# A change to a kernel

A Trainium2 kernel in raw Bass. Each change is traced through the code before it is run; then its result is given, and at the end why.

## The inputs

From the reference program:

~~~python
D_MODEL = 2048
BATCH = 1
SEQ = 256
DEPTH = 1
DEC_BATCH = 8
DEC_SEQ = 1
PAST_LEN = 2048
PAGE_SIZE = 128
N_MEM = 256
CHUNK = 128
GMLP_GROUPS = 6
GMLP_GROUP_DIM = 128
GMLP_WIDTH = GMLP_GROUPS * GMLP_GROUP_DIM
POOL_WINDOWS = (2, 4, 8, 16)
POOL_GROUPS = len(POOL_WINDOWS)
POOL_GROUP_DIM = 192
POOL_WIDTH = POOL_GROUPS * POOL_GROUP_DIM
POOL_STATE = max(POOL_WINDOWS) - 1
XA_HEADS = 4
XA_HEAD_DIM = 128
XA_WIDTH = XA_HEADS * XA_HEAD_DIM
N_BRANCHES = 3
IN_WIDTH = 2 * GMLP_WIDTH + POOL_WIDTH + XA_WIDTH + N_BRANCHES * D_MODEL
SPLITS = (GMLP_WIDTH, 2 * GMLP_WIDTH, 2 * GMLP_WIDTH + POOL_WIDTH,
          2 * GMLP_WIDTH + POOL_WIDTH + XA_WIDTH)
N_EXPERT_GROUPS = 4
EXPERTS_PER_GROUP = 8
N_EXPERTS = N_EXPERT_GROUPS * EXPERTS_PER_GROUP
TOP_K = 2
D_EXPERT = 512
EPS = 1e-6
kernel_name = "hybrid_gmlp_pool_memxattn_hmoe_step"
_drawn_inputs = setup_inputs
def setup_inputs(seed: int = 0) -> dict:
    key = jax.random.key(seed)
    ks = iter(jax.random.split(key, 48))
    f32 = jnp.float32
    def nrm(shape, scale):
        return jax.random.normal(next(ks), shape, f32) * scale
    def gain(shape):
        return 1.0 + 0.05 * jax.random.normal(next(ks), shape, f32)
    G, E = N_EXPERT_GROUPS, EXPERTS_PER_GROUP
    return {
        "x_prompt": nrm((BATCH, SEQ, D_MODEL), 1.0),
        "x_sample": nrm((DEC_BATCH, DEC_SEQ, D_MODEL), 1.0),
        "mem_prompt": nrm((BATCH, N_MEM, D_MODEL), 1.0),
        "cache_mem_k": nrm((DEPTH, DEC_BATCH, N_MEM, XA_HEADS, XA_HEAD_DIM), 1.0),
        "cache_mem_v": nrm((DEPTH, DEC_BATCH, N_MEM, XA_HEADS, XA_HEAD_DIM), 1.0),
        "state_pool": nrm((DEPTH, DEC_BATCH, POOL_STATE, POOL_WIDTH), 1.0),
        "g_mix": gain((DEPTH, D_MODEL)),
        "w_in": nrm((DEPTH, D_MODEL, IN_WIDTH), D_MODEL ** -0.5),
        "ln_v_g": gain((DEPTH, GMLP_WIDTH)),
        "ln_v_b": nrm((DEPTH, GMLP_WIDTH), 0.02),
        "w_s": nrm((DEPTH, GMLP_GROUPS, CHUNK, CHUNK), CHUNK ** -0.5),
        "b_s": gain((DEPTH, GMLP_GROUPS, CHUNK)),
        "w_pool": nrm((DEPTH, POOL_GROUPS, POOL_GROUP_DIM, POOL_GROUP_DIM), POOL_GROUP_DIM ** -0.5),
        "pool_scale": gain((DEPTH, POOL_WIDTH)),
        "g_mem": gain((DEPTH, D_MODEL)),
        "w_mkv": nrm((DEPTH, D_MODEL, 2 * XA_WIDTH), D_MODEL ** -0.5),
        "w_br_a": nrm((DEPTH, GMLP_WIDTH, D_MODEL), GMLP_WIDTH ** -0.5),
        "w_br_b": nrm((DEPTH, POOL_WIDTH, D_MODEL), POOL_WIDTH ** -0.5),
        "w_br_c": nrm((DEPTH, XA_WIDTH, D_MODEL), XA_WIDTH ** -0.5),
        "w_o": nrm((DEPTH, D_MODEL, D_MODEL), D_MODEL ** -0.5),
        "g_ffn": gain((DEPTH, D_MODEL)),
        "w_rg": nrm((DEPTH, D_MODEL, G), D_MODEL ** -0.5),
        "b_rg": nrm((DEPTH, G), 0.01),
        "w_re": nrm((DEPTH, G, D_MODEL, E), D_MODEL ** -0.5),
        "b_re": nrm((DEPTH, G, E), 0.01),
        "w_gate": nrm((DEPTH, G, E, D_MODEL, D_EXPERT), D_MODEL ** -0.5),
        "w_up": nrm((DEPTH, G, E, D_MODEL, D_EXPERT), D_MODEL ** -0.5),
        "w_down": nrm((DEPTH, G, E, D_EXPERT, D_MODEL), D_EXPERT ** -0.5),
        "g_final": gain((D_MODEL,)),
    }
def setup_inputs(seed=0):
    import zlib
    import numpy as np
    out = dict(_drawn_inputs(seed))
    spreads = {}
    factors = {'ln_v_b': 2.935, 'b_re': 8.39}
    for name, (base, spread) in spreads.items():
        noise = np.random.default_rng([zlib.crc32(name.encode()), seed]).standard_normal(out[name].shape)
        drawn = base * np.exp(spread * noise) if base else spread * noise
        out[name] = __import__('jax').numpy.asarray(drawn.astype(out[name].dtype))
    for name, factor in factors.items():
        out[name] = (out[name] * factor).astype(out[name].dtype)
    return out
~~~

## The kernel

This version passes the check below. Parts that the changes do not touch are left out, as marked.

~~~python
import concourse.bass as bass
from concourse import mybir
from contextlib import ExitStack
F32 = mybir.dt.float32
F32R = mybir.dt.float32r
I32 = mybir.dt.int32
ALU = mybir.AluOpType
ACT = mybir.ActivationFunctionType
AX = mybir.AxisListType
P = 128
D = 2048
KT = D // P
TP, TS = 256, 8
T = TP + TS
TILES = ((0, P), (P, P), (TP, TS))
NM = 256
NH, DH = 4, 128
GG = 6
BW = GG * P
PG = 192
WINDOWS = (2, 4, 8, 16)
NST = 15
PAD = 16
NG, NE = 4, 8
NX = NG * NE
DE = 512
EPS = 1e-6
SCALE = float(DH) ** -0.5
CAP = 32
EPR = 4
ROUNDS = NX // EPR
CHUNK = 4096
CC = CHUNK // KT
FAR = 10000.0
N_MKV, N_Z, N_GRP = 8, 22, 8
N_OUT = N_Z + 8 * N_GRP
N_UNIT = N_MKV + N_OUT + KT
PIECES = 2
Z_COLS = (768, 1024, 1280, 2304, 2560, 1536, 1792, 2048, 0, 256, 512)
GATE_COL = 2816
Z_V, Z_Q, Z_P, Z_U, Z_G = 8, 14, 18, 24, 30
Z_O = Z_G + 6 * N_GRP
Z_END = Z_O + 16
EARLY = (2, 3, 1, 9, 4)
CPR = 24
CREDIT = 8
PAIRS = CPR // 2
PAIR_SLOT = [4, 3, 0, 1, 2] * 2 + [0, 1]
HIGH_FIRST = (True, False, False, False, True)
SINGLES = 10
STAGED = 6
FIRST_PLACE = {c: c for c in range(6)} | {c: c - 1 for c in range(7, 11)} | {c: c - 11 for c in range(11, 21)} | {21: 4, 22: 5, 23: 6}
# ... lines 53 to 58 stand in the diff
    _n += count
    return _n - count
A_R = _span(1)
A_VR = _span(2)
A_RM = _span(1)
A_VN = _span(6)
A_SC, A_HO = [0] * NH, [0] * NH
A_SC[0] = _span(1)
A_SC[1] = _span(1)
A_SS = _span(1)
A_HO[0] = _span(1)
A_ST = _span(1)
A_SC[2] = _span(1)
A_HO[1] = _span(1)
A_SC[3] = _span(1)
A_SO = _span(1)
A_HO[2] = _span(1)
A_OT = _span(1)
A_HO[3] = _span(1)
A_MX = _span(5)
A_PL = _span(6)
A_O = _span(KT)
A_LT = _span(1)
A_POS = _span(1)
A_E = _n
AUX, TURN = 5, 4
JPR = 22
BR_PARTS = ((12, 16), (0, 6), (6, 12))
JOB_LATE, JOB_PW, JOB_H, JOB_NEXT, JOB_S = 8, 11, 12, 13, (14, 17, 20)
S0, G0 = 32, 64
ACC = ((0, P, 0, P), (0, P, P, P), (S0, S0 + TS, TP - S0, S0 + TS))
HRING = 4
LG = 36
POOL_IN = ((0, 1), (0, 1, 2), (1, 2), (3, 4), (3, 4, 5), (4, 5))
N_PB = sum(len(ks) for ks in POOL_IN)
def branch_kernel(nc, io, outs):
    (x_prompt, x_sample, x_cols, mem_prompt, mem_cols, k_cols, cache_v, state_cols, gain_cols, dense_units, ln_v_g, ln_v_b,
     w_s_cols, b_s, pool_blocks, router_cols, b_rg, b_re, expert_chunks, g_final) = io
    (y_prompt, y_sample, new_k, new_v, new_st_p, new_st_s, new_gv) = outs
    ctx = ExitStack()
    with ctx:
        def sb(name, n, dt=F32):
            return ctx.enter_context(nc.sbuf_tensor(name, [P, n], dt))
        def sem(name):
            return ctx.enter_context(nc.semaphore(name))
        arena = -(-nc.sbuf_base // 32) * 32
        ring = sb("ring", 4 * CHUNK + P)
        x_all = sb("x_all", 3 * D)
        trunk = sb("trunk", 3 * KT * T)
        side = sb("side", 17424 + CHUNK)
        ident = sb("ident", P)
        small = sb("small", 304)
        npass_i = sb("npass_i", 1, I32)
        bank = [ctx.enter_context(nc.psum_tensor(f"bank{i}", [P, 512], F32)) for i in range(8)]
        def view(t, at, *dims):
            n = 1
            for d in dims:
                n *= d
            v = t[:, at:at + n]
            if len(dims) == 1:
                return v
            names = "abc"[:len(dims)]
            pat = f"p ({' '.join(names)}) -> p {' '.join(names)}"
            return v.rearrange(pat, **dict(zip(names, dims)))
        x = view(x_all, 0, 3, D)
        brT = view(trunk, KT * T, KT, T)
        memT = view(trunk, 2 * KT * T, KT, NM)
        xT = view(x_all, 0, KT, T)
        x_rows = view(trunk, 0, 2, D)
        mem_rows = view(trunk, 2 * KT * T, 2, D)
        mem_squares = view(trunk, KT * T + 2 * BW, D)
# ... lines 130 to 133 left out
        at = 0
        xs_rows, squares = view(side, 0, D), view(side, D, D)
# ... lines 136 to 143 left out
        at = 4096
# ... lines 145 to 185 left out
        TRUNK0 = 4 * CHUNK + P + 3 * D
# ... lines 187 to 200 left out
        pair = [view(ring, 0, 2 * CHUNK), view(ring, UNIT0, 2 * CHUNK), view(trunk, 0, 2 * CHUNK),
                view(side, 4096, 2 * CHUNK), view(side, 12544, 2 * CHUNK)]
        def place(c):
            s = PAIR_SLOT[c // 2]
            return s, ((c % 2 == 1) != HIGH_FIRST[s]) * CHUNK
        stage = view(trunk, 2 * CHUNK, CHUNK)
        def words(c, n0, n1, first):
# ... lines 208 to 210 left out
            return pair[s][:, at + n0:at + n1]
# ... lines 212 to 214 left out
        hs, h = view(side, 2048, 512), view(side, 2048, 4, P)
        hT = view(side, 3072, 4, P)
        PwT = view(side, 3784, T)
        at = 2048
# ... lines 219 to 254 left out
        at = 12288
# ... lines 256 to 263 left out
        at = 12544 + 2 * CHUNK
# ... lines 265 to 274 left out
        acc2 = view(trunk, 2 * CHUNK, 2, D)
        xgT = view(side, 0, KT, P)
        P01 = trunk[:, CHUNK + 3 * D + KT * P:].rearrange("p (t e c) -> p t e c", t=3, e=EPR)
        P01f = view(trunk, CHUNK + 3 * D + KT * P, 3, P)
        g_row = x_all[G0:G0 + 1, 2 * D:3 * D]
        g_sb = view(side, 2 * P, 1536)
        hrow = x_all.rearrange("p (t j c) -> p t j c", t=3, j=KT)
        def acc(t, c0, c1):
            return acc2[:, t, c0:c1] if t < 2 else x[S0:S0 + TS, 2, c0:c1]
# ... lines 284 to 287 left out
        one_d, ss_part, slot_rms = view(small, 230, 1), view(small, 231, 3), view(small, 234, 1)
        ssm, ssx, ssh = view(small, 60, 2), view(small, 62, 3), view(small, 65, 3)
        ssk = view(small, 136, 3, KT)
        eps_col, ssf, ss_most = view(small, 244, 1), view(small, 245, 3), view(small, 248, 3)
        ssh4 = view(small, 259, 3, 4)
# ... lines 293 to 302 left out
        full = [sem(f"pair{i}_full") for i in range(5)]
        second_in, last_in = [sem(f"second{q}_in") for q in range(PAIRS - 1)], sem("last_in")
# ... lines 305 to 313 left out
        aux_ready, aux_done = sem("aux_ready"), sem("aux_done")
# ... lines 315 to 336 left out
        e_used, p_ready, p_step, silu_done, h_ready, y_ready = (
            sem("e_used"), sem("p_ready"), sem("p_step"), sem("silu_done"), sem("h_ready"), sem("y_ready"))
        sq_done, f_var, f_sqrt, f_rms = sem("sq_done"), sem("f_var"), sem("f_sqrt"), sem("f_rms")
# ... lines 340 to 349 left out
        def pair_fills(q):
            return sum(16 for k in range(q + 1) if PAIR_SLOT[k] == PAIR_SLOT[q])
        def round_fills(q):
            return sum(16 for k in range(PAIRS) if PAIR_SLOT[k] == PAIR_SLOT[q])
        units_v = dense_units.rearrange("m p n -> p m n")
        chunk_v = expert_chunks.rearrange("r c p n -> p c r n")
        pair_v = expert_chunks.rearrange("r (q t) p n -> r q (t p n)", t=2).rearrange("r q (p m) -> p q r m", p=P)
# ... lines 357 to 361 left out
        def _(sp):
# ... lines 363 to 440 left out
            with sp.Fori(0, N_GRP - 1) as g:
                for u in range(2, 10):
                    sp.wait_ge(*lo_after(N_Z + u - 2, g))
                    if u == 6:
                        sp.sem_inc(sp_step, 1)
                    unit_load(sp, bass.ds(g * 8 + (N_MKV + N_Z + u), 1), u % 2)
            def residual(k):
                sp.dma_start(hcol[:, k % HRING:k % HRING + 2, :], x_cols[:, k:k + 2, :]).then_inc(xcol_in[k // 2 % 2], 16)
            def words_of(c, n0, n1, round_of, signal, first=False):
                at = place(c)[1]
                src = chunk_v[:, c, round_of, n0:n1] if c // 2 == PAIRS - 1 else pair_v[:, c // 2, round_of, at + n0:at + n1]
                sp.dma_start(words(c, n0, n1, first).rearrange("p (o n) -> p o n", o=1), src).then_inc(signal, 16)
            def one_load(c, round_of, first=False):
                words_of(c, 0, CHUNK, round_of, second_in[c // 2] if c % 2 else full[PAIR_SLOT[c // 2]], first)
            def first_load(c):
                if c % 2 == 0 and pair_fills(c // 2) > 16:
                    sp.wait_ge(full[PAIR_SLOT[c // 2]], pair_fills(c // 2) - 16)
                if c < CPR - 1:
# ... lines 459 to 462 left out
            def pair_load(q, round_of):
                s = PAIR_SLOT[q]
                if q < PAIRS - 1:
                    sp.sem_inc(second_in[q], 16)
                    sp.dma_start(pair[s].rearrange("p (o n) -> p o n", o=1), pair_v[:, q, round_of, :]).then_inc(full[s], 16)
                else:
                    one_load(2 * q, round_of)
                    words_of(2 * q + 1, 0, CHUNK // 2, round_of, last_in)
                    words_of(2 * q + 1, CHUNK // 2, CHUNK, round_of, half_full)
            for n in range(N_OUT - 6, N_OUT + 16):
                next_unit(N_MKV + n)
                if n == N_OUT - 6:
                    sp.wait_ge(aux_done, A_PL + 6)
                    sp.dma_start(wr, router_cols).then_inc(router_in, 16)
                    sp.dma_start(lgb[:, 0:NG], row(b_rg[0], P)).then_inc(router_in, 16)
                    sp.dma_start(lgb[:, NG:36], row(b_re[0].rearrange("g e -> (g e)"), P)).then_inc(router_in, 16)
                    first_load(0)
                if n == N_OUT - 4:
                    residual(0)
                    residual(2)
                if n >= N_OUT:
                    k = n - N_OUT
                    if k == 3:
                        sp.wait_ge(merged, 2 + 2 * N_GRP)
                    if k >= 6 and k % 2 == 0:
                        sp.wait_ge(aux_ready, A_O + k - 4)
                        sp.wait_ge(lg_ready, k // 2 - 2)
                        residual(k - 2)
                    if k == 2:
                        sp.wait_ge(x_zero, 1)
                        sp.dma_start(g_row, g_final.rearrange("(o n) -> o n", o=1)).then_inc(gfin_in, 16)
                    if 3 <= k < 3 + 2 * len(EARLY) and k % 2:
                        first_load(EARLY[k // 2 - 1])
            sp.wait_ge(aux_ready, A_O + KT - 4)
            sp.wait_ge(lg_ready, KT // 2 - 2)
            residual(KT - 2)
            for half, signal in ((0, half0_full), (1, second_in[2])):
                sp.wait_ge(*lo_after(N_OUT + 14 + half))
                words_of(5, half * (CHUNK // 2), (half + 1) * (CHUNK // 2), slice(0, 1), signal, True)
            sp.wait_ge(z_ready, Z_END - 1)
            first_load(7)
            sp.wait_ge(z_ready, Z_END)
            for c in (STAGED, 8, 10):
                first_load(c)
            sp.wait_ge(rows_last, 1)
            sp.dma_start(x[S0:S0 + TS, 2, :], x[0:TS, 2, :]).then_inc(acc2_in, 16)
            sp.wait_ge(np_ready, 1)
            npass = sp.value_load(npass_i[0:1, 0:1], min_val=1, max_val=9)
            def pair_after(q, p, base, of_round):
                if p is not None:
                    sp.wait_ge(e_used, base + (p + 1))
                pair_load(q, of_round)
            def ones_after(q, p, base, of_round):
                for i in range(2):
                    if p is not None:
                        sp.wait_ge(e_used, base + (p + i))
                    one_load(2 * q + i, of_round)
            def first_after(c, p):
                sp.wait_ge(e_used, CREDIT + (p + 1))
                first_load(c)
            for c in range(11, 21):
                first_after(c, c - 11 if c < 17 else c - 10)
            for c in (21, 22, 23):
                first_after(c, c - 6)
            for q, p in ((0, 12), (1, 14), (4, 20), (2, 22), (3, 23)):
                pair_after(q, p, CREDIT, slice(1, 2))
            with sp.Fori(0, npass) as k:
# ... lines 530 to 538 stand in the diff
                for q in range(LAST_PAIR + 1, PAIRS - 1):
                    ones_after(q, FREED_BY[q], last, slice(ROUNDS - 1, ROUNDS))
                pair_after(11, FREED_BY[11], last, slice(ROUNDS - 1, ROUNDS))
                with sp.If(k < npass - 1):
                    for q in range(5):
                        ones_after(q, AHEAD[q], last, slice(0, 1))
                    base = (k + 1) * (ROUNDS * CPR) + CREDIT
                    for q in range(5, 10):
                        ones_after(q, FREED_BY[q], base, slice(0, 1))
                    pair_after(10, FREED_BY[10], base, slice(0, 1))
                    for q in (0, 1):
                        pair_after(q, AHEAD[q], base, slice(1, 2))
                    pair_after(11, FREED_BY[11], base, slice(0, 1))
                    for q in (2, 3, 4):
                        pair_after(q, AHEAD[q], base, slice(1, 2))
                sp.nop()
            for i in range(4):
                t, cols = i // 2, slice(i % 2 * 1024, (i % 2 + 1) * 1024)
                sp.wait_ge(y_final, i + 1)
                if i == 3:
                    sp.wait_ge(ya_final, 1)
                sp.dma_start(y_prompt[0, t * P:(t + 1) * P, cols], acc2[:, t, cols]).then_inc(y_out, 16)
            sp.wait_ge(y_final, 5)
            sp.wait_ge(ya_final, 2)
            sp.dma_start(y_sample[:, 0, :], acc(2, 0, D)).then_inc(y_out, 16)
            sp.wait_ge(y_out, 80)
        @block.gpsimd
        def _(pool):
            nc.gpsimd.memset(ident[:, :], 0.0).then_inc(pool_chain, 1)
            pool.wait_ge(pool_chain, 1)
            nc.gpsimd.affine_select(out=ident[:, :], in_=ident[:, :], compare_op=ALU.not_equal, fill=1.0, base=0,
                                    pattern=[[-1, P]], channel_multiplier=1).then_inc(id_ok, 1)
            nc.gpsimd.memset(ones_0, 1.0).then_inc(ones_ok, 1)
            nc.gpsimd.memset(spread_g, 0.0).then_inc(spread_ok, 1)
            pool.wait_ge(spread_ok, 1)
            nc.gpsimd.memset(spread_g[G0:G0 + 1, :], 1.0).then_inc(spread_ok, 1)
            pool.wait_ge(spread_ok, 2)
            pool.wait_ge(z_ready, N_MKV)
            nc.gpsimd.memset(ppad_flat, 0.0).then_inc(zero_ok, 1)
            nc.gpsimd.memset(qpad_flat, 0.0).then_inc(zero_ok, 1)
            nc.gpsimd.iota(rc, pattern=[[0, 4], [1, 16]], base=1, channel_multiplier=0,
                           allow_small_or_imprecise_dtypes=True).then_inc(rc_ok, 1)
            pool.wait_ge(const_in, 32)
            nc.gpsimd.affine_select(out=wsT, in_=wsT, compare_op=ALU.is_ge, fill=0.0, base=0,
                                    pattern=[[0, GG], [1, P]], channel_multiplier=-1).then_inc(wsT_ok, 1)
            pool.wait_ge(aux_ready, A_SO + 1)
            nc.gpsimd.memset(x[:, 2, :], 0.0).then_inc(x_zero, 1)
            pool.wait_ge(router_in, 48)
            nc.gpsimd.tensor_tensor(wr, wr, gffnr.unsqueeze(2).to_broadcast([P, KT, 36]), ALU.mult).then_inc(wr_ok, 1)
            pool.wait_ge(br_ready, 2 * N_GRP)
            pool.wait_ge(merged, 2 + 2 * N_GRP)
            nc.gpsimd.memset(lgT, 0.0).then_inc(lt_ok, 1)
            nc.gpsimd.tensor_tensor(fold, ident[:, 0:LG], ident[:, 64:64 + LG], ALU.add).then_inc(lt_ok, 1)
            nc.gpsimd.memset(shift[0:TS, 0:S0], 0.0).then_inc(shift_ok, 1)
            nc.gpsimd.tensor_copy(shift[0:TS, S0:S0 + TS], ident[0:TS, 0:TS]).then_inc(shift_ok, 1)
            nc.gpsimd.memset(comb, 0.0).then_inc(tri_ok, 1)
            nc.gpsimd.memset(sel4, 0.0).then_inc(tri_ok, 1)
            nc.gpsimd.iota(cut2, pattern=[[1, NE]], base=2 - (NE - 1), channel_multiplier=0,
                           allow_small_or_imprecise_dtypes=True).then_inc(tri_ok, 1)
            nc.gpsimd.iota(cut1, pattern=[[1, NE]], base=1 - (NE - 1), channel_multiplier=0,
                           allow_small_or_imprecise_dtypes=True).then_inc(tri_ok, 1)
            nc.gpsimd.iota(cidx, pattern=[[1, CAP]], base=0, channel_multiplier=0,
                           allow_small_or_imprecise_dtypes=True).then_inc(tri_ok, 1)
            nc.gpsimd.iota(rev, pattern=[[-1, NE]], base=NE, channel_multiplier=0,
                           allow_small_or_imprecise_dtypes=True).then_inc(tri_ok, 1)
            nc.gpsimd.iota(thr, pattern=[[CAP, 9]], base=0, channel_multiplier=0,
                           allow_small_or_imprecise_dtypes=True).then_inc(tri_ok, 1)
# ... lines 606 to 609 left out
            nc.gpsimd.memset(PwT, 0.0).then_inc(y_ready, 1)
# ... lines 611 to 614 left out
        def _(act):
# ... lines 616 to 624 left out
            def hi_piece(b, p):
                js = slice(p * KT // PIECES, (p + 1) * KT // PIECES)
                nc.scalar.activation(w_hi[b][:, js, :], raw[b][:, js, :], ACT.Copy).then_inc(hi_done, 1)
# ... lines 628 to 634 left out
            def mem_high(q):
                act.wait_ge(mem_in[q], 16)
                for j in range(4 * q, 4 * q + 4):
                    nc.scalar.activation(mem_hi[:, j, :], memT[:, j, :], ACT.Copy, scale=gmemc[:, j:j + 1]).then_inc(mem_hi_done, 1)
            def take_kv(n):
                next_hi(n)
                if n < NH:
                    nc.scalar.activation(kT[:, n, :], take_z(n)[:, 0:NM], ACT.Copy).then_inc(z_done, 1)
                else:
                    act.sem_inc(z_done, 1)
            def row_sums(rows, n, i, out=squares):
                link(nc.scalar.activation(out[0:n, :], rows, ACT.Square, accum_out=ss_all[0:n, i:i + 1]))
            def xn_high(q):
                act.wait_ge(xn_done, q + 1)
                js = slice(4 * q, 4 * q + 4)
                nc.scalar.activation(xn_hi[:, js, :], xT[:, js, :], ACT.Copy).then_inc(xn_hi_done, 1)
            act.wait_ge(ss_zero, 3)
            nc.scalar.activation(small[:, 228:229], eps_col, ACT.Sqrt)
# ... lines 653 to 671 left out
            nc.scalar.activation(rx, ssx, ACT.Sqrt, scale=1.0 / D, bias=eps_col).then_inc(x_sqrt, 1)
# ... lines 673 to 682 left out
            def row_squares(k):
                act.wait_ge(aux_ready, A_O + k + 1)
                ps = bank[2 + (A_O + k + TURN) % AUX]
                for t, (_, n) in enumerate(TILES):
                    nc.scalar.activation(sq_rows[0:n, t, :], ps[0:n, t * P:(t + 1) * P], ACT.Square, scale=D ** -0.5,
                                         accum_out=ssk[0:n, t, k:k + 1]).then_inc(sq_blk, 1)
            def exp_head(hd):
# ... lines 690 to 693 left out
                for t in range(2):
                    ins = nc.scalar.activation(Pp[hd % 2][t],
                                               ps[:, t * NM:(t + 1) * NM], ACT.Exp, bias=negm[:, hd, t:t + 1],
                                               scale=SCALE, accum_out=rs[:, hd, t:t + 1])
# ... lines 698 to 700 left out
            def exp_sample():
                act.wait_ge(negm_ready, 3)
                nc.scalar.activation(Ps, bank[2 + (A_SS + TURN) % AUX][:, 0:NM], ACT.Exp, bias=snegm,
                                     scale=SCALE, accum_out=srs).then_inc(exp_done, 1)
            def probs_columns(hd):
# ... lines 706 to 708 left out
                nc.scalar.activation(PpT_flat[hd % 2], bank[7][:, :], ACT.Copy).then_inc(ht_done, 1)
# ... lines 710 to 712 left out
            def take_q(n):
                next_hi(n)
                nc.scalar.activation(qT[:, n - Z_Q, :], take_z(n)[:, 0:T], ACT.Copy).then_inc(z_done, 1)
            def take_p(n):
                next_hi(n)
                nc.scalar.activation(pT[:, n - Z_P, PAD:PAD + T], take_z(n)[:, 0:T], ACT.Copy).then_inc(z_done, 1)
# ... lines 719 to 730 left out
            nc.scalar.activation(rm, ssm, ACT.Sqrt, scale=1.0 / D, bias=eps_col).then_inc(mem_sqrt, 1)
# ... lines 732 to 736 left out
            exp_head(0)
            exp_head(1)
            take_p(Z_P + 1)
            exp_sample()
            take_p(Z_P + 2)
            probs_columns(0)
            take_p(Z_P + 3)
            probs_columns(1)
            exp_head(2)
            take_p(Z_P + 4)
            exp_head(3)
            act.wait_ge(ln_var, 1)
            nc.scalar.activation(lvar, lvar, ACT.Sqrt).then_inc(ln_sqrt, 1)
            take_p(Z_P + 5)
            probs_columns(2)
            take_u(Z_U)
            probs_columns(3)
            for n in range(Z_U + 1, Z_G):
                take_u(n)
            act.wait_ge(aux_done, A_MX + 5)
            act.wait_ge(gv_out, 16)
            def gate_unit(g, u):
                used = (z_ready, g * 6 + (Z_G + u + 1)) if u < 6 else (br_ready, g * 2 + (u - 5))
                split_hi(u % 2, raw_count(N_Z + u + 2, g), used)
                if u < 2:
                    act.wait_ge(merged, g * 2 + (u + 1))
                if u < 6:
                    nc.scalar.activation(sg[:, u % 2, u // 2, :], bank[u % 2][:, 0:T], ACT.Sigmoid).then_inc(z_done, 1)
            def branch_high(i):
                j0, j1 = BR_PARTS[i]
                nc.scalar.activation(br_hi[:, j0:j1, :], brT[:, j0:j1, :], ACT.Copy).then_inc(br_hi_done, 1)
            for u in range(8):
                gate_unit(0, u)
                if u == 1:
                    act.wait_ge(aux_done, A_PL + 6)
                    act.wait_ge(kv_out, 48)
                    act.wait_ge(st_out, 32)
                if 1 <= u < 4:
                    branch_high(u - 1)
            with act.Fori(1, N_GRP) as g:
                for u in range(8):
                    gate_unit(g, u)
            nc.scalar.activation(rm, rm, ACT.Sqrt)
            for k in range(KT):
                if k + 2 < KT:
                    split_hi(k % 2, raw_count(N_OUT + k + 2), (z_ready, Z_O + k + 1))
                if k < KT - 1:
                    row_squares(k)
            act.wait_ge(lg_ready, KT // 2)
            act.wait_ge(lt_ok, 1)
            nc.scalar.activation(lgT[64:64 + LG, :], bank[7][64:64 + LG, 0:T], ACT.Copy).then_inc(lgt_ready, 1)
            act.wait_ge(h_var, 1)
            nc.scalar.activation(rh, ssh, ACT.Sqrt, bias=eps_col).then_inc(h_sqrt, 1)
            act.wait_ge(aux_ready, A_O + KT)
            ps = bank[2 + (A_O + KT - 1 + TURN) % AUX]
            act.wait_ge(x_zero, 1)
            nc.scalar.activation(x[0:TS, 2, D - P:D], ps[0:TS, 2 * P:3 * P], ACT.Copy)
            nc.scalar.activation(x[:, 0:2, D - P:D], ps[:, 0:2 * P].rearrange("p (t c) -> p t c", t=2),
                                 ACT.Copy).then_inc(rows_last, 1)
            act.wait_ge(lg_exp_in, 1)
            nc.scalar.activation(r4[0], r4[0], ACT.Exp).then_inc(lg_exp, 1)
            act.wait_ge(z_ready, Z_END)
            act.wait_ge(lg_exp_in, 2)
            nc.scalar.activation(r1[5], r1[5], ACT.Exp).then_inc(lg_exp, 1)
            act.wait_ge(e_used, CREDIT + STAGED + 1)
            for t in range(2):
# ... lines 803 to 828 stand in the diff
                nc.scalar.activation(y[p0:p1, 0, :], bank[2 + t][p0:p1, :], ACT.Square, scale=D ** -0.5,
                                     accum_out=ssf[p0:p1, t:t + 1]).then_inc(fin_sq, 1)
                act.wait_ge(fin_sq, t + 1)
                nc.scalar.activation(rx[p0:p1, t:t + 1], ssf[p0:p1, t:t + 1], ACT.Sqrt,
                                     bias=ss_most[p0:p1, t:t + 1]).then_inc(f_sqrt, 1)
            act.wait_ge(f_rms, 2)
            nc.scalar.activation(acc2[:, 1, 1024:1536], acc2[:, 1, 1024:1536], ACT.Copy, scale=rx[:, 1:2]).then_inc(ya_final, 1)
            act.wait_ge(f_rms, 3)
            nc.scalar.activation(acc(2, 0, 1536), acc(2, 0, 1536), ACT.Copy, scale=rx[S0:S0 + TS, 2:3]).then_inc(ya_final, 1)
        @block.vector
        def _(dve):
            chain = [0]
            def link(ins):
                chain[0] += 1
                ins.then_inc(dve_chain, 1)
                dve.wait_ge(dve_chain, chain[0])
            def take(job):
                dve.wait_ge(aux_ready, job + 1)
                return bank[2 + (job + TURN) % AUX]
            V = nc.vector
            nc.vector.memset(small[:, 60:68], 1.0).then_inc(ss_zero, 1)
            V.memset(pT[:, :, 0:PAD], 0.0).then_inc(pad_ok, 1)
            V.memset(small[:, 259:271], 1.0).then_inc(ss_zero, 1)
            V.memset(one_d, 1.0 / D).then_inc(pad_ok, 1)
            V.memset(eps_col, EPS).then_inc(ss_zero, 1)
            V.memset(small[:, 288:296], 1.0).then_inc(sq_done, 1)
            V.memset(rx, 1.0).then_inc(merged, 2)
            V.memset(rm, 1.0).then_inc(e_used, CREDIT)
            def split_lo(n, g=0, pieces=range(PIECES)):
                for p in pieces:
                    js = slice(p * KT // PIECES, (p + 1) * KT // PIECES)
                    dve.wait_ge(hi_done, g * (8 * PIECES) + (PIECES * (N_MKV + n) + p + 1))
                    V.tensor_tensor(w_lo[n % 2][:, js, :], raw[n % 2][:, js, :], w_hi[n % 2][:, js, :],
                                    ALU.subtract).then_inc(lo_done, 1)
            def mem_low(q):
                for j in range(4 * q, 4 * q + 4):
                    dve.wait_ge(mem_hi_done, j + 1)
                    V.scalar_tensor_tensor(out=mem_lo[:, j, :], in0=memT[:, j, :], scalar=gmemc[:, j:j + 1],
                                           in1=mem_hi[:, j, :], op0=ALU.mult, op1=ALU.subtract).then_inc(mem_ready, 1)
            def root_diag(root, i0, i1):
                link(V.reciprocal(r_all[:, i0:i1], r_all[:, i0:i1]))
                dve.wait_ge(id_ok, 1)
                for i in range(i0, i1):
                    V.tensor_scalar(diag[:, i, :], ident[:, :], r_all[:, i:i + 1], None, ALU.mult).then_inc(dg0_ready, 1)
            def xn_scale(q):
                ps = take(A_R)
                for j in range(4 * q, 4 * q + 4):
                    ins = V.scalar_tensor_tensor(out=xT[:, j, :], in0=xT[:, j, :], scalar=gmixc[:, j:j + 1],
                                                 in1=ps[:, 0:T], op0=ALU.mult, op1=ALU.mult)
                    if j == KT - 1:
                        ins.then_inc(aux_done, 1)
                        dve.wait_ge(aux_done, A_R + 1)
                        ins = dve.nop()
                ins.then_inc(xn_done, 1)
            def xn_low(q):
                dve.wait_ge(xn_hi_done, q + 1)
                js = slice(4 * q, 4 * q + 4)
                V.tensor_tensor(xn_lo[:, js, :], xT[:, js, :], xn_hi[:, js, :], ALU.subtract).then_inc(xn_ready, 1)
            split_lo(-8, pieces=(0,))
            dve.wait_ge(gcol_in, 16)
            mem_low(0)
            mem_low(1)
            split_lo(-8, pieces=(1,))
            mem_low(2)
            mem_low(3)
            split_lo(-7)
# ... lines 895 to 931 left out
            for t, (_, n) in enumerate(TILES):
# ... lines 933 to 939 left out
            def ln_stats(t):
# ... lines 941 to 946 left out
                link(V.tensor_tensor_reduce(out=ln_sq[0:n, :], in0=v, in1=v, scale=1.0, scalar=0.0,
                                            op0=ALU.mult, op1=ALU.add, accum_out=lvar[0:n, t:t + 1]))
# ... lines 949 to 1016 left out
            def pool_group(g, src, other):
# ... lines 1018 to 1026 left out
                for k, p0, p1 in pieces:
                    V.scalar_tensor_tensor(out=diff[p0:p1, k, PAD:TP], in0=src[p0:p1, k, 2 * PAD:PAD + TP], scalar=1.0 / w,
                                           in1=pT[p0:p1, k, 2 * PAD:PAD + TP], op0=ALU.mult, op1=ALU.subtract)
                    link(V.tensor_tensor(tmp16[p0:p1, :], src[p0:p1, k, PAD:2 * PAD], rc[p0:p1, g, :], ALU.mult))
                    link(V.tensor_tensor(diff[p0:p1, k, 0:PAD], tmp16[p0:p1, :], pT[p0:p1, k, PAD:2 * PAD], ALU.subtract))
                    link(V.tensor_reduce(wsum[p0:p1, :], ext[p0:p1, k, :, PAD - w:PAD], AX.X, ALU.add))
                    link(V.scalar_tensor_tensor(out=diff[p0:p1, k, TP:T], in0=wsum[p0:p1, :], scalar=1.0 / w,
                                                in1=pT[p0:p1, k, PAD + TP:PAD + T], op0=ALU.mult, op1=ALU.subtract))
# ... lines 1035 to 1045 left out
            for g, w in enumerate(WINDOWS):
# ... lines 1047 to 1082 left out
            def merge(g, b):
# ... lines 1084 to 1095 left out
                cols = bass.ds(g * (2 * T) + b * T, T)
# ... lines 1097 to 1107 left out
            with dve.Fori(1, N_GRP) as g:
# ... lines 1109 to 1170 left out
            for p1, t0, t1 in ((P, 0, 2), (TS, 2, 3)):
                n = t1 - t0
                hot = ohg[0:p1, t0:t1].unsqueeze(3).to_broadcast([p1, n, NG, NE])
                V.tensor_tensor(sel[0:p1, t0:t1], hot, t8[0:p1, t0:t1].unsqueeze(2).to_broadcast([p1, n, NG, NE]),
# ... lines 1175 to 1201 left out
            def take_gather(q, base, job):
                dve.wait_ge(aux_ready, base + (A_E + job + 1))
                V.tensor_tensor(xgT[:, 2 * q:2 * q + 2, :], bank[7 - job % 2][:, 0:2 * P].rearrange("p (j t) -> p j t", j=2),
                                gffnr[:, 2 * q:2 * q + 2].unsqueeze(2).to_broadcast([P, 2, P]), ALU.mult).then_inc(aux_done, 1)
            for jj, (b, signal, count, done) in enumerate(((7, first_turned, 1, first_taken), (5, aux_ready, A_E + 1, aux_done))):
# ... lines 1207 to 1219 left out
            for p1, t0, t1 in ((P, 0, 2), (TS, 2, 3)):
                n = t1 - t0
                hot = ohg[0:p1, t0:t1].unsqueeze(3).to_broadcast([p1, n, NG, NE])
                V.tensor_tensor(comb[0:p1, t0:t1], hot, esel[0:p1, t0:t1].unsqueeze(2).to_broadcast([p1, n, NG, NE]),
# ... lines 1224 to 1229 left out
            with dve.Fori(0, npass) as k:
                with dve.Fori(0, ROUNDS) as r:
                    it = k * ROUNDS + r
                    def add(n, job):
                        for t, (p0, p1, _, _) in enumerate(ACC):
                            dve.wait_ge(aux_ready, it * JPR + (A_E + job + t + 1))
                            xv = acc(t, n * 512, (n + 1) * 512)
                            V.tensor_tensor(xv, xv, bank[7 - (job + t) % 2][p0:p1, :], ALU.add).then_inc(aux_done, 1)
                    for q in range(1, 8):
# ... lines 1239 to 1241 left out
                        dve.wait_ge(aux_ready, it * JPR + (A_E + q + 1))
                        if q == 7:
                            V.tensor_copy(slot_rms, bank[6][:, 2 * P:2 * P + 1])
# ... lines 1245 to 1248 left out
                    for t, (p0, p1, _, _) in enumerate(ACC):
                        dve.wait_ge(aux_ready, it * JPR + (A_E + JOB_LATE + t + 1))
                        V.tensor_copy(acc(t, 3 * 512, D), bank[2 + t][p0:p1, :]).then_inc(aux_done, 1)
                    dve.wait_ge(aux_ready, it * JPR + (A_E + JOB_PW + 1))
                    V.tensor_copy(PwT, bank[7 - JOB_PW % 2][:, 0:T]).then_inc(aux_done, 1)
                    slot_hot(bass.ds(r * EPR + EPR, EPR), it + 2)
                    slot_weights(bass.ds(r * EPR + EPR, EPR))
# ... lines 1256 to 1258 left out
                    dve.wait_ge(silu_done, it + 1)
                    dve.wait_ge(e_used, it * CPR + (CREDIT + 16))
                    V.scalar_tensor_tensor(out=h.rearrange("s j p -> s (j p)"), in0=bank[1][:, :], scalar=slot_rms, in1=hs,
                                           op0=ALU.mult, op1=ALU.mult).then_inc(h_ready, 1)
                    dve.wait_ge(aux_ready, it * JPR + (A_E + JOB_H + 1))
                    V.tensor_copy(hT.rearrange("p j s -> p (j s)"), bank[7 - JOB_H % 2][:, :]).then_inc(aux_done, 1)
                    take_gather(0, it * JPR, JOB_NEXT)
                    dve.wait_ge(sq_done, it * 9 + 1)
                    add(0, JOB_S[0])
                    add(1, JOB_S[1])
                    add(2, JOB_S[2])
                V.tensor_scalar(cidx, cidx, float(CAP), None, ALU.add).then_inc(cidx_step, 1)
                dve.wait_ge(cidx_step, k + 1)
            dve.wait_ge(sq_done, npass * (9 * ROUNDS) + 1)
            link(V.tensor_reduce(ss_most, ssh4[:, :, 0:3], AX.X, ALU.add))
            V.tensor_scalar(ss_most, ss_most, EPS, None, ALU.add).then_inc(f_var, 1)
            for t, (p0, p1, _, _) in enumerate(ACC):
                V.tensor_tensor(acc(t, 0, 1024), acc(t, 0, 1024), g_sb[p0:p1, 0:1024], ALU.mult)
            dve.wait_ge(g_ready, npass * (4 * ROUNDS))
            for t, (p0, p1, _, _) in enumerate(ACC):
                link(V.tensor_tensor(acc(t, 1024, 1536), acc(t, 1024, 1536), bank[0][p0:p1, :], ALU.mult))
            def root(t):
                p0, p1, _, _ = ACC[t]
                dve.wait_ge(f_sqrt, t + 1)
                V.reciprocal(rx[p0:p1, t:t + 1], rx[p0:p1, t:t + 1]).then_inc(f_rms, 1)
                dve.wait_ge(f_rms, t + 1)
            def scale(t, c0, c1):
                return V.tensor_scalar(acc(t, c0, c1), acc(t, c0, c1), rx[:, t:t + 1], None, ALU.mult)
            def scale_last(t):
                p0, p1, _, _ = ACC[t]
                return V.scalar_tensor_tensor(out=acc(t, 1536, D), in0=bank[2 + t][p0:p1, :], scalar=rx[p0:p1, t:t + 1],
                                              in1=g_sb[p0:p1, 1024:1536], op0=ALU.mult, op1=ALU.mult)
            root(0)
            scale(0, 0, 1024).then_inc(y_final, 1)
            scale(0, 1024, 1536)
            scale_last(0).then_inc(y_final, 1)
            root(1)
            scale(1, 0, 1024).then_inc(y_final, 1)
# ... lines 1297 to 1300 left out
        def _(pe):
# ... lines 1302 to 1398 left out
            for t, (t0, cnt) in enumerate(TILES):
# ... lines 1400 to 1459 left out
            def pooled():
# ... lines 1461 to 1463 left out
                for k, ks in enumerate(POOL_IN):
# ... lines 1465 to 1472 left out
            def branches(g):
                pe.wait_ge(br_split, 3)
                for b in range(2):
                    pe.wait_ge(merged, g * 2 + (b + 1))
                    for i, (k0, k1) in enumerate(((0, 6), (6, 12), (12, 16))):
# ... lines 1478 to 1485 left out
            with pe.Fori(1, N_GRP) as g:
# ... lines 1487 to 1490 left out
            def out_rows(k):
                ps = aux(A_O + k)
                pe.wait_ge(z_done, Z_O + k + 1)
                for t, (t0, cnt) in enumerate(TILES):
# ... lines 1495 to 1517 left out
            def stay_busy(n, b=1):
                for _ in range(n):
# ... lines 1520 to 1532 left out
            for t, (t0, cnt) in enumerate(TILES):
# ... lines 1534 to 1537 left out
            for t in range(2):
                if t == 0:
                    pe.wait_ge(aux_done, A_O + KT - 1)
                mm(bank[2 + t][:, :], ident[:, :], x[:, t, 3 * 512:D], start=True, stop=True)
            pe.wait_ge(shift_ok, 2)
            mm(bank[4][0:S0 + TS, :], shift[0:TS, :], x[0:TS, 2, 3 * 512:D], start=True, stop=True)
# ... lines 1544 to 1553 left out
            def gather(q, base, job):
                pe.wait_ge(aux_done, base + (A_E + job - 1))
# ... lines 1556 to 1573 left out
            for jj, (b, signal) in enumerate(((7, first_turned), (5, aux_ready))):
# ... lines 1575 to 1584 left out
            def expert_round(it, first):
                def eaux(q):
                    pe.wait_ge(aux_done, it * JPR + (A_E + q - 1))
                    return bank[7 - q % 2]
                def scatter_late():
                    pe.wait_ge(y_ready, it * 4 + 1)
# ... lines 1591 to 1593 left out
                    for t, (_, _, t0, cnt) in enumerate(ACC):
                        mm(bank[2 + t][0:cnt, :], PwT[:, t0:t0 + cnt], y[:, 1, :], start=False,
                           stop=True).then_inc(aux_ready, 1)
                def last_columns(t):
                    cnt = ACC[t][3]
                    rows = acc2[:, t, 3 * 512:D] if t < 2 else x[:, 2, 3 * 512:D]
# ... lines 1600 to 1602 left out
                def scatter(n):
                    for t, (_, _, t0, cnt) in enumerate(ACC):
                        ps = eaux(JOB_S[n] + t)
                        if t == 0:
                            pe.wait_ge(y_ready, it * 4 + (n + 2))
                        mm(ps[0:cnt, :], PwT[:, t0:t0 + cnt], y[:, n % 2, :], start=True, stop=True).then_inc(aux_ready, 1)
                for c in range(CPR):
                    if 1 <= c < 8:
                        pe.wait_ge(aux_done, it * JPR + (A_E + c))
# ... lines 1612 to 1618 left out
                    if c == 8:
                        ps = eaux(JOB_PW)
                        pe.wait_ge(p_ready, it + 1)
                        for t, (t0, cnt) in enumerate(TILES):
                            ins = tr(ps[:, t0:t0 + cnt], Pwf[0:cnt, t, :], ident[0:cnt, 0:cnt])
                        ins.then_inc(aux_ready, 1)
                    if c == 0:
                        pe.wait_ge(aux_done, it * JPR + (A_E + JOB_NEXT + 1 - JPR))
                    elif c < 8:
                        pe.wait_ge(even_taken, it * 7 + c)
                    if c == 17:
                        pe.wait_ge(p_step, it + 2)
                        gather(0, it * JPR, JOB_NEXT)
                    if c in (18, 20, 22):
                        scatter((c - 18) // 2)
                    if c == 19:
                        pe.wait_ge(aux_done, it * JPR + (A_E + JOB_LATE + 3))
                        last_columns(0)
                    if c == 14:
                        pe.wait_ge(aux_done, it * JPR + (A_E + JOB_PW + 1))
# ... lines 1639 to 1647 left out
                    if c == 16:
# ... lines 1649 to 1653 left out
                        pe.wait_ge(aux_done, it * JPR + (A_E + JOB_H + 1))
                    if c % 2 == 0:
                        pe.wait_ge(full[PAIR_SLOT[c // 2]], it * round_fills(c // 2) + pair_fills(c // 2))
                    elif c < CPR - 1:
                        pe.wait_ge(second_in[c // 2], it * 16 + 16)
                    elif c == CPR - 1:
                        pe.wait_ge(last_in, it * 16 + 16)
                    for jj in range(2):
                        w = weights(c, jj, first)
                        if jj and c < 8:
                            pe.wait_ge(aux_done, it * JPR + (A_E + c + 1))
                        if jj and c == CPR - 1:
# ... lines 1666 to 1676 left out
                    ins.then_inc(e_used, 1)
            expert_round(0, True)
            with pe.Fori(1, npass * ROUNDS) as it:
                expert_round(it, False)
            pe.wait_ge(y_ready, npass * (4 * ROUNDS) + 1)
            for t, (_, _, t0, cnt) in enumerate(ACC):
# ... lines 1683 to 1688 left out
def pack_experts(w_gate, w_up, w_down):
    import numpy as np
    out = np.empty((ROUNDS, CPR, P, CHUNK), np.float32)
    into = out.reshape(ROUNDS, CPR, P, 2, EPR, DE)
    for i, w in enumerate((w_gate, w_up)):
        w = np.asarray(w).reshape(ROUNDS, EPR, KT // 2, 2, P, DE)
        into[:, 8 * i:8 * i + 8] = w.transpose(0, 2, 4, 3, 1, 5)
    w = np.asarray(w_down).reshape(ROUNDS, EPR, 2, 2, P, 4, 512)
    into[:, 16:].reshape(ROUNDS, 4, 2, P, 2, EPR, 512)[:] = w.transpose(0, 5, 2, 4, 3, 1, 6)
    for q in range(PAIRS - 1):
        order = slice(None, None, -1) if HIGH_FIRST[PAIR_SLOT[q]] else slice(None)
        both = out[:, 2 * q:2 * q + 2][:, order].transpose(0, 2, 1, 3)
        out[:, 2 * q:2 * q + 2] = np.ascontiguousarray(both).reshape(ROUNDS, 2, P, CHUNK)
    return out
def columns(*rows):
    import numpy as np
    x = np.concatenate([np.asarray(r).reshape(-1, D) for r in rows])
    return np.ascontiguousarray(x.reshape(-1, KT, P).transpose(2, 1, 0))
def pack_units(w_mkv, w_in, w_br_a, w_br_b, w_br_c, w_o):
# ... lines 1708 to 1720 left out
    for g in range(N_GRP):
        for u in range(8):
            c0 = g * CC + u % 2 * P
            put(N_MKV + N_Z + 8 * g + u, branches[:, c0:c0 + P] if u >= 6 else
                win[:, GATE_COL + u // 2 * D + c0:GATE_COL + u // 2 * D + c0 + P])
# ... lines 1726 to 1737 left out
def pool_blocks(w_pool):
    import numpy as np
    full = np.zeros((BW, BW), np.float32)
    for g in range(4):
        full[g * PG:(g + 1) * PG, g * PG:(g + 1) * PG] = np.asarray(w_pool)[0, g]
    blocks = [full[kb * P:(kb + 1) * P, k * P:(k + 1) * P] for k, ks in enumerate(POOL_IN) for kb in ks]
# ... lines 1744 to 1750 left out
def router_columns(w_rg, w_re):
    import numpy as np
    both = np.concatenate([np.asarray(w_rg)[0], np.asarray(w_re)[0].transpose(1, 0, 2).reshape(D, NX)], axis=1)
    return np.ascontiguousarray(both.reshape(KT, P, NG + NX).transpose(1, 0, 2))
def kernel(**inputs):
# ... lines 1756 to 1774 left out
    for i, shape in enumerate(_OUTS):
# ... lines 1776 to 1778 left out
    res = [_np.asarray(r.results[0][f"out_{i}"]).reshape(shape) for i, shape in enumerate(_OUTS)]
# ... lines 1780 to 1783 left out
~~~

## The check

Each version is built for the chip and then run in the instruction-level simulator with its race detector on. The run must end, and the outputs must be finite and agree with the reference within bounds. A version can fail by a data race, a semaphore race, a deadlock, NaN or inf, wrong values, a read of memory that it has not written, or a refusal by the build. The simulator fills memory that was never written with NaN and refuses most reads of bytes that still belong to an earlier tile.

## Change 1, to the kernel above

~~~diff
--- before.py
+++ after.py
@@ -53,6 +53,7 @@
 FREED_BY = {5: 1, 6: 3, 7: 5, 8: 7, 9: 9, 10: 15, 11: 17}
 AHEAD = {0: None, 1: None, 2: 21, 3: 23, 4: None}
 LAST_PAIR = 7
+BY_ACT = (8, 2, 3)
 _n = 0
 def _span(count):
     global _n
@@ -530,9 +531,11 @@
                 with sp.Fori(1, ROUNDS - 1) as r:
                     at = k * (ROUNDS * CPR) + r * CPR + CREDIT
                     for q in range(5, PAIRS):
-                        pair_after(q, FREED_BY[q], at, bass.ds(r, 1))
+                        if q not in BY_ACT:
+                            pair_after(q, FREED_BY[q], at, bass.ds(r, 1))
                     for q in range(5):
-                        pair_after(q, AHEAD[q], at, bass.ds(r + 1, 1))
+                        if q not in BY_ACT:
+                            pair_after(q, AHEAD[q], at, bass.ds(r + 1, 1))
                 last = k * (ROUNDS * CPR) + ((ROUNDS - 1) * CPR + CREDIT)
                 for q in range(5, LAST_PAIR + 1):
                     pair_after(q, FREED_BY[q], last, slice(ROUNDS - 1, ROUNDS))
@@ -803,26 +806,37 @@
                 nc.scalar.activation(acc2[:, t, :], x[:, t, :], ACT.Copy).then_inc(acc_ready, 1)
             act.wait_ge(np_ready, 1)
             npass = act.value_load(npass_i[0:1, 0:1], min_val=1, max_val=9)
+            def pair_by_act(q, round_of):
+                s = PAIR_SLOT[q]
+                act.sem_inc(second_in[q], 16)
+                act.dma_start(pair[s].rearrange("p (o n) -> p o n", o=1), pair_v[:, q, round_of, :]).then_inc(full[s], 16)
+            def act_round(it, this=None, next=None):
+                act.wait_ge(e_used, it * CPR + (CREDIT + 8))
+                if this is not None:
+                    pair_by_act(8, this)
+                nc.scalar.activation(hs, bank[0][:, :], ACT.Silu, scale=slot_rms).then_inc(silu_done, 1)
+                for n in range(4):
+                    act.wait_ge(e_used, it * CPR + (CREDIT + 18 + 2 * n))
+                    if n:
+                        act.wait_ge(sq_done, it * 9 + (3 * n + 1))
+                    nc.scalar.activation(y[:, n % 2, :], bank[2 + n][:, :], ACT.Copy).then_inc(y_ready, 1)
+                    if n >= 2 and next is not None:
+                        pair_by_act(n, next)
+                    if n == 0:
+                        nc.scalar.activation(ssf[:, 2:3], eps_col, ACT.Sqrt)
+                    for t, (p0, p1, _, _) in enumerate(ACC):
+                        if n == 3:
+                            break
+                        q = 3 * n + t
+                        act.wait_ge(aux_done, it * JPR + (A_E + JOB_S[n] + t + 1))
+                        act.wait_ge(sq_done, it * 9 + (q + 1))
+                        nc.scalar.activation(y[p0:p1, 1 - n % 2, :], acc(t, n * 512, (n + 1) * 512), ACT.Square,
+                                             scale=D ** -0.5, accum_out=ssh4[p0:p1, t, n:n + 1]).then_inc(sq_done, 1)
             with act.Fori(0, npass) as k:
-                with act.Fori(0, ROUNDS) as r:
-                    it = k * ROUNDS + r
-                    act.wait_ge(e_used, it * CPR + (CREDIT + 8))
-                    nc.scalar.activation(hs, bank[0][:, :], ACT.Silu, scale=slot_rms).then_inc(silu_done, 1)
-                    for n in range(4):
-                        act.wait_ge(e_used, it * CPR + (CREDIT + 18 + 2 * n))
-                        if n:
-                            act.wait_ge(sq_done, it * 9 + (3 * n + 1))
-                        nc.scalar.activation(y[:, n % 2, :], bank[2 + n][:, :], ACT.Copy).then_inc(y_ready, 1)
-                        if n == 0:
-                            nc.scalar.activation(ssf[:, 2:3], eps_col, ACT.Sqrt)
-                        for t, (p0, p1, _, _) in enumerate(ACC):
-                            if n == 3:
-                                break
-                            q = 3 * n + t
-                            act.wait_ge(aux_done, it * JPR + (A_E + JOB_S[n] + t + 1))
-                            act.wait_ge(sq_done, it * 9 + (q + 1))
-                            nc.scalar.activation(y[p0:p1, 1 - n % 2, :], acc(t, n * 512, (n + 1) * 512), ACT.Square,
-                                                 scale=D ** -0.5, accum_out=ssh4[p0:p1, t, n:n + 1]).then_inc(sq_done, 1)
+                act_round(k * ROUNDS)
+                with act.Fori(1, ROUNDS - 1) as r:
+                    act_round(k * ROUNDS + r, bass.ds(r, 1), bass.ds(r + 1, 1))
+                act_round(k * ROUNDS + (ROUNDS - 1))
             act.wait_ge(f_var, 1)
             for t, (p0, p1, _, _) in enumerate(ACC):
                 act.wait_ge(fin_ready, t + 1)
~~~

### Trace

1. Hunks in order.
 - Constants: adds `BY_ACT = (8, 2, 3)`.
 - SP's `Fori(1, ROUNDS - 1)`: pairs 8, 2 and 3 are skipped, together with their `e_used` waits, `second_in` increments and DMAs on `full`.
 - ACT: adds `pair_by_act` (`second_in[q]`, `full[s]`, slot `pair[s]`), moves the round body into `act_round`, and splits the round loop into round 0, rounds 1..6 and round 7.

2. Slots. `PAIR_SLOT = [4, 3, 0, 1, 2] * 2 + [0, 1]` puts pairs 0 and 5 in slot 4, 1 and 6 in slot 3, 2, 7 and 10 in slot 0, 3, 8 and 11 in slot 1, and 4 and 9 in slot 2. Chunk c belongs to pair c // 2, and PE ends each chunk with `ins.then_inc(e_used, 1)`. So `e_used` at base + (p + 1) means chunk p of that round has been consumed.

3. Does every (pair, round) still load exactly once? `ROUNDS` = 32 / 4 = 8. In the old SP loop r = 1..6 loaded pair 8 of round r and pairs 2 and 3 of round r + 1. `act_round(k * ROUNDS)` loads nothing. r = 1 loads pair 8 of round 1 and pairs 2, 3 of round 2; r = 6 loads pair 8 of round 6 and pairs 2, 3 of round 7. The last call loads nothing, and SP's code around the loop still covers round 0, round 1's first pairs and round 7. The counts agree.

4. Does ACT issue pair 8 too early? Its old gate was `FREED_BY[8]` = 7, so base + 8. ACT's gate is `it * CPR + (CREDIT + 8)`, the same value. Chunk 7 is the second half of pair 3, the earlier tenant of slot 1. Closed by that wait.

5. Do pairs 2 and 3 go too early on ACT? The old gates are 21 and 23, so base + 22 and base + 24. At n = 2 ACT waits for `CREDIT + 18 + 4` = +22, at n = 3 for `CREDIT + 18 + 6` = +24. Chunk 21 ends pair 10 in slot 0, chunk 23 ends pair 11 in slot 1. Both match.

6. Can `full[0]` or `full[1]`, now fed from two queues, be met by the wrong increments? In slot 1, pair 8 (ACT) goes after chunk 7, pair 11 (SP) after chunk 17, the next pair 3 (ACT) after chunk 23. Each gate is reached only after PE waited on the previous fill of that slot. Slot 0 is alike: pair 7 after chunk 5, pair 10 after chunk 15, pair 2 after chunk 21. `act.sem_inc(second_in[q], 16)` also follows PE's consumption of the preceding fill of that pair, and PE waits on `full` before it uses the odd chunk. No two fills are in flight on these semaphores.

7. Is a DMA from ACT legal? It is a plain copy, no cast, DRAM to SBUF; the Trainium skill's DMA page gives ACT as an HWDGE issuer. `bass.ds(r + 1, 1)` reaches 7 at r = 6, within 8 rounds.

8. Now the loads that stay on SP, with the removed waits listed. In the old loop the tail per round was: pair 11 at +18, pairs 0 and 1 with `AHEAD` None, pair 2 at +22, pair 3 at +24, pair 4 with `AHEAD` None. `pair_after` says `if p is not None: sp.wait_ge(e_used, base + (p + 1))`, so a None entry relies on an earlier wait of the same queue.
 New tail: pair 9 at +10, pair 10 at +16, pair 11 at +18, then pairs 0, 1 and 4 with no wait.

9. Are pairs 0 and 1 still covered? Pair 0 replaces pair 5 (chunks 10, 11) and pair 1 replaces pair 6 (chunks 12, 13). The +18 wait shows chunk 17 done, so both are free.

10. Is pair 4 still covered? It goes to slot 2, `view(trunk, 0, 2 * CHUNK)`, whose tenant is pair 9, chunks 18 and 19. Freeing it needs `e_used` at base + 20. The former +22 and +24 waits for pairs 2 and 3 gave that; both have left SP. The strongest wait before it now is pair 11's base + 18.
 Numbers for k = 0, r = 1: base = 24 + 8 = 32. SP passes at `e_used` >= 50, issues pair 11, 0, 1 and then pair 4 of round 2 into slot 2. PE at 50 has finished chunk 17 of round 1 and has chunks 18 and 19, both in slot 2, still to read; they finish at 51 and 52.

11. Does something else order it? `pair_load` for q = 4 issues `sem_inc(second_in[4], 16)` and the DMA with no further wait. The waits that ACT took over hold only ACT's queue. `AHEAD[4]` stays None. Between the pair 4 write and the PE reads of chunks 18 and 19 there is no edge. It is also unordered with the write of pair 9 itself: PE's `full[2]` wait for that fill comes at chunk 18, after the +18 point, and the DMA page states that two DMAs on one queue are not ordered in completion. The same repeats for r = 2..6.

12. Side effect: two fills may then be open on `full[2]`, so PE's wait at chunk 18 could be met by a mix of increments. That is a semaphore race too, but a DMA's increment lands after its data, so the overlapping write of slot 2 comes before the increment. Values may also be wrong, if round 2's weights land first.

13. Weighing: ACT's own loads are gated exactly as before, and the fault is on the loads left behind. The unordered write of pair 4 over pair 9 in slot 2 exists on every schedule, from round 1 of the first pass. The mixed count on `full[2]` ranks second, wrong values third. The forecast is a data race in SBUF.

Verdict before the run: it fails with a data race (chance of passing: 4 in 100).

### Result

The version failed with a data race.

~~~text
RaceCondition: Single-core race (core 0)
WRITE(trunk) without proper synchronization with prior op WRITE(trunk) that updates pair2_full to 64, but this WRITE only waited on pair2_full >= 48. Both are SDMA packets (numbered per (queue, engine) ring, over the whole run, in the order their producers registered them): prior is packets on HWDGE queue of SP (qSPDynamicHW) engines 0,1,2,3,4,5,6,7,8,9,10,11,12,13,14,15 (#196 on engine 0); current is packets on HWDGE queue of SP (qSPDynamicHW) engines 0,1,2,3,4,5,6,7,8,9,10,11,12,13,14,15 (#203 on engine 0): same ring (engine 0), but no packet from #196 up to (not including) #203 carries DMB  [cut]
Prior Instruction I-471 :  SP DMACopy out=[dt.float32@trunk_set:[[12672, 128], [1, 8192]], R64[SP_bcreg0_lo:SP_bcreg0_hi]] in=[dt.float32@in_expert_chunks_set:R[SP_tmp_469][[8192, 128], [1, 8192]], R64[SP_bcreg0_lo:SP_bcreg0_hi]] queue=qSPDynamicHW mode=Copy oob_is_err=True cce_op=AluOpType.bypass single_packet=False ant_dge_precooked=True  update:S[pair2_full]+=16
Current Instruction I-518 :  SP DMACopy out=[dt.float32@trunk_set:[[12672, 128], [1, 8192]], R64[SP_bcreg0_lo:SP_bcreg0_hi]] in=[dt.float32@in_expert_chunks_set:R[SP_tmp_516][[8192, 128], [1, 8192]], R64[SP_bcreg0_lo:SP_bcreg0_hi]] queue=qSPDynamicHW mode=Copy oob_is_err=True cce_op=AluOpType.bypass single_packet=False ant_dge_precooked=True  update:S[pair2_full]+=16
~~~

## Trying a fix

Steps 10 and 11 found this fault: `pair2_full` at 64 is pair 9 of round 1, and I-518, knowing only 48, is pair 4 of round 2. The message's ring remark is cut. Pair 4 needs its own wait for chunk 19, `AHEAD[4]` = 19.

~~~diff
--- before.py
+++ after.py
@@ -52,5 +52,5 @@
 FIRST_PLACE = {c: c for c in range(6)} | {c: c - 1 for c in range(7, 11)} | {c: c - 11 for c in range(11, 21)} | {21: 4, 22: 5, 23: 6}
 FREED_BY = {5: 1, 6: 3, 7: 5, 8: 7, 9: 9, 10: 15, 11: 17}
-AHEAD = {0: None, 1: None, 2: 21, 3: 23, 4: None}
+AHEAD = {0: None, 1: None, 2: 21, 3: 23, 4: 19}
 LAST_PAIR = 7
 BY_ACT = (8, 2, 3)
~~~

SP now holds pair 4 until `e_used` reaches base + 20, after PE has waited on pair 9's fill and read chunks 18 and 19. That orders the writes, the reads and the counts on `full[2]`. In `ones_after` the new waits are +19 and +20, already implied by pair 3's +24. PE reaches +20 without the held load, so no cycle appears. The remaining risk is a fault between the two issuing queues on slots 0 and 1. Chance of passing: 90 in 100.

The patched version passed the check.

The pass bears out the forecast, and the patch cures the fault: it restores the order that slot 2 needs and keeps pairs 8, 2 and 3 on ACT. It gives up only the chance to issue pair 4 before chunk 19 is consumed. At the other uses of `AHEAD[4]` the added waits are already met by pair 3's. The entries for pairs 0 and 1 still lean on neighbouring waits, soundly here. The patched version was not run on a chip.

## Why change 1 failed

The Trainium skill's DMA page gives the rule: one queue does not order a DMA's write after an earlier DMA's write, so the issuing engine has to wait for proof of completion. Before the change, SP's waits for pairs 2 and 3 stood ahead of pair 4 and gave that proof; `if q not in BY_ACT` removed both. A chip could be harmed too, since weights can be mixed or replaced before use.

The trace in hindsight. The trace's forecast was right. Step 10 decided it, by setting the wait that pair 4's slot needs against the one that SP still holds. Step 11 also named the write against an earlier write, which is the pair that the message prints.

Step 12's second fault, the mixed count on `full[2]`, goes with the same repair: the new wait follows PE's wait for pair 9's fill, so pair 4's increment is ordered after the increments which that wait counted. The patched version's pass agrees with steps 3 to 7 on the loads moved to ACT, as far as the simulator shows. The deciding steps rest on printed lines.

To carry over. When loads move from one DMA queue to another, check every load left behind whose own waits, if it has any, do not already free its slot: the slot may have been protected only by a wait that moved away with a neighbour.
